# A change to a kernel

A Trainium2 kernel in raw Bass. Each change is traced through the code before it is run; then its result is given, and at the end why.

## The inputs

From the reference program:

~~~python
D_MODEL = 1024
BATCH = 1
SEQ = 512
DEPTH = 1
CHUNK = 64
D_SHORT = D_MODEL
D_CONF = D_MODEL
SHORT_K = 3
CONF_K = 31
D_FF = -(-8 * D_MODEL // (3 * 256)) * 256
N_MOD = 6
EPS = 1e-6
LN_EPS = 1e-5
SPLITS = (D_SHORT, 2 * D_SHORT, 3 * D_SHORT,
          3 * D_SHORT + D_CONF, 3 * D_SHORT + 2 * D_CONF,
          3 * D_SHORT + 2 * D_CONF + D_MODEL)
D_IN = 3 * D_SHORT + 2 * D_CONF + 2 * D_MODEL
DEPTH_2 = 2
N_A_LAYERS = DEPTH_2 // 2
N_B_LAYERS = DEPTH_2 - N_A_LAYERS
GDN_HEADS = 8
GDN_DK = 128
GDN_DV = 128
GDN_QK_WIDTH = GDN_HEADS * GDN_DK
GDN_V_WIDTH = GDN_HEADS * GDN_DV
GDN_CONV = 4
GDN_CHUNK = 64
GDN_IN_WIDTH = 2 * GDN_QK_WIDTH + 2 * GDN_V_WIDTH + 2 * GDN_HEADS
FOX_HEADS = 16
FOX_HD = 64
FOX_WIDTH = FOX_HEADS * FOX_HD
FOX_QBLOCK = 128
KV_WIDTH = 2 * FOX_WIDTH + FOX_HEADS
D_FF_2 = int(math.ceil(8 * D_MODEL / 3 / 256) * 256)
RMS_EPS = 1e-6
_drawn_inputs = setup_inputs
def setup_inputs(seed=0):
    out = dict(first_inputs(seed))
    for name, value in second_inputs(seed + 1).items():
        if name != "x":
            out[name + "_2"] = value
    return out
def setup_inputs(seed=0):
    import zlib
    import numpy as np
    out = dict(_drawn_inputs(seed))
    spreads = {}
    factors = {'conv_conf_b': 6.405, 'conf_ln_g': 4.876, 'conf_ln_b': 8.0}
    for name, (base, spread) in spreads.items():
        noise = np.random.default_rng([zlib.crc32(name.encode()), seed]).standard_normal(out[name].shape)
        drawn = base * np.exp(spread * noise) if base else spread * noise
        out[name] = __import__('jax').numpy.asarray(drawn.astype(out[name].dtype))
    for name, factor in factors.items():
        out[name] = (out[name] * factor).astype(out[name].dtype)
    return out
~~~

## The kernel

This version passes the check below. Parts that the changes do not touch are left out, as marked.

~~~python
from contextlib import ExitStack, contextmanager
import concourse.bass as bass
import numpy as np
from concourse import mybir
F32 = mybir.dt.float32
F32R = mybir.dt.float32r
BF16 = mybir.dt.bfloat16
ACT = mybir.ActivationFunctionType
ALU = mybir.AluOpType
P = 128
D = 1024
T = 512
KT = D // P
DFF = 2816
FT = DFF // P
RING = 4
AHEAD = RING
# ... lines 18 to 20 left out
ADA_COLS = 256
ADA_BUFS = 3
ADA_CHUNKS = 6 * D // ADA_COLS
ADA_FIRST = 2 * D // ADA_COLS
ADA_ON_PE = (0, 2, 4, 6)
ADA_ON_DVE = [k for k in range(ADA_CHUNKS) if k not in ADA_ON_PE]
# ... lines 27 to 33 stand in the diff
    _n += _w
# ... lines 35 to 42 stand in the diff
    _n += _w
UNITS = _n
COUNT = dict(PHASES)
INPUTS = [("h1", 8), ("short", 8), ("conf", 8), ("mixed", 8), ("ffn_x", 8), ("ffn_h", FT),
          ("gdn_x", 8), ("gdn_o", 8), ("ffn_x_a", 8), ("ffn_h_a", FT),
          ("kv_x", 8), ("q_x", 8), ("fox_o", 8), ("ffn_x_b", 8), ("ffn_h_b", FT)]
# ... lines 49 to 52 left out
HEADS, DH = 8, 128
CH = 128
NCH = T // CH
LEVELS = 7
FOX_HEADS, FOX_D = 16, 64
# ... lines 58 to 61 left out
class Steps:
# ... lines 63 to 74 left out
    def step(self, ins):
        ins.then_inc(self.sem, 1)
        self.n += 1
        return self.value()
    def after(self, mark):
        if mark is not None:
            self.eng.wait_ge(self.sem, mark)
    def wait(self):
        self.eng.wait_ge(self.sem, self.value())
# ... lines 84 to 90 stand in the diff
            return nc.alloc_sbuf_tensor_at(name, shape, dt, offset=where)
        place = [-(-nc.sbuf_base // 32) * 32]
        def sb(name, shape, dt=F32):
            t = at(name, place[0], shape, dt)
            place[0] += -(-int(np.prod(shape[1:])) * 4 // 32) * 32
            return t
# ... lines 97 to 100 left out
        XB = place[0]
        x_hi = sb("x_hi", [P, KT, T], F32R)
        x_lo = sb("x_lo", [P, KT, T], F32R)
        par = sb("par", [P, NPARAM])
# ... lines 105 to 107 left out
        ones = sb("ones", [P, P])
# ... lines 109 to 112 left out
        total = sb("total", [P, T])
        square = sb("square", [P, T])
        rstd = sb("rstd", [P, T])
        act_out = sb("act_out", [P, 2, T])
        tmp = sb("tmp", [P, T])
        prod_pad = sb("prod_pad", [P, 3 + T])
# ... lines 119 to 128 stand in the diff
        f_hi = at("f_hi", BIG, [P, FT, T], F32R)
        f_lo = at("f_lo", BIG + FT * T * 4, [P, FT, T], F32R)
        held = at("held", BIG + (2 * FT - 4) * T * 4, [P, 4, T])
# ... lines 132 to 166 left out
        forget_sum = at("forget_sum", XB + 16384, [16, T])
# ... lines 168 to 170 left out
        bank = [ctx.enter_context(nc.psum_tensor(f"bank{b}", [P, T], F32)) for b in range(8)]
# ... lines 172 to 181 left out
        w_used = sem("w_used")
        tail_done = sem("tail_done")
        bank_free = sem("bank_free")
        x_ready = sem("x_ready")
        gated = sem("gated")
        inputs_landed = sem("inputs_landed")
# ... lines 188 to 207 left out
        rstd_joined = sem("rstd_joined")
# ... lines 209 to 215 left out
        tok_pe = sem("tok_pe")
        tok_act = sem("tok_act")
        tok_dve = sem("tok_dve")
        masks_landed = sem("masks_landed")
# ... lines 220 to 241 left out
        forget_copied = sem("forget_copied")
# ... lines 243 to 337 left out
        def _(act):
            st = Steps(act, act_steps)
            def round_unit(u, i=None, per=0):
                if u + (0 if i is None else per) >= UNITS + per * (i is not None):
                    return
                s = u % RING
                if i is None:
                    landed, free = 16 * (u // RING + 1), u - RING + 1
                else:
                    landed, free = i * (16 * per // RING) + 16 * (u // RING + 1), i * per + (u - RING + 1)
                act.wait_ge(raw_landed[s], landed)
                if u >= RING or i is not None:
                    act.wait_ge(w_used, free)
                nc.scalar.activation(w_hi[:, s, :], raw[:, s, :], ACT.Copy).then_inc(w_rounded, 1)
# ... lines 352 to 424 left out
            nc.scalar.activation(silu_c[:], par[:, PCOL["c"]:PCOL["c"] + 8], ACT.Silu).then_inc(silu_c_ready, 1)
            act.wait_ge(inputs_landed, 16)
# ... lines 427 to 432 left out
            def load_ada(k):
                ada_chunk_used(act, k - ADA_BUFS)
                act.dma_start(ada_w[:, k % ADA_BUFS, :, :], ada[k]).then_inc(ada_landed[k % ADA_BUFS], 16)
# ... lines 436 to 439 left out
            with act.Fori(0, 2) as i:
                for j in range(12):
                    if j % 3 == 0:
                        act.wait_ge(w_used, i * 12 + (u0 + j + 1))
                        act.wait_ge(bank_free, i * 12 + (u0 + j + 2))
# ... lines 445 to 447 left out
                    for n in taps_beside(j):
                        m = i + 6
                        weight = conv_weight("conv_conf_w", CONF_K, m, n)
                        if n == 0:
                            act.wait_ge(bank_free, u0 + RING)
                            nc.scalar.activation(tile(UC, m), tile(U, m)[:, 0:T], ACT.Identity, scale=weight,
                                                 bias=par[:, bass.ds(m + PCOL["conv_conf_b"], 1)]
                                                 ).then_inc(tap_scaled, 1)
                        else:
                            act.wait_ge(tap_added, i * (POOL_TAPS - 1) + n)
                            nc.scalar.activation(ada_acc[:, (n - 1) % 2, :], tile(U, m)[:, n:n + T], ACT.Copy,
                                                 scale=weight).then_inc(tap_scaled, 1)
            u0 = FIRST["mix_a"]
            for j in range(16):
                load_ada(ADA_FIRST + j)
                if j % 2 == 1:
                    act.wait_ge(w_used, u0 + j + 1)
                    act.wait_ge(bank_free, u0 + j // 2 * 2 + 2)
# ... lines 466 to 471 left out
            for j in range(8):
                act.wait_ge(w_used, u0 + j + 1)
                act.wait_ge(bank_free, u0 + j + RING)
                nc.scalar.activation(gate[:, j, :], bank[(u0 + j) % RING][:], ACT.Sigmoid).then_inc(bank_free, 1)
                round_unit(u0 + j + AHEAD)
                act.wait_ge(ln_scaled, j + 1)
                nc.scalar.activation(UC[:, j, :], UC[:, j, :], ACT.Silu, scale=pcol("conf_ln_g", j),
                                     bias=pcol("conf_ln_b", j)).then_inc(ln_silu, 1)
# ... lines 480 to 483 left out
            def last_tiles(m0):
                for m in range(m0, m0 + 4):
# ... lines 486 to 491 left out
                    nc.scalar.activation(act_out[:, 1, :], X[:, m, :], ACT.Square, scale=pcol("final_norm_g", m)
                                         ).then_inc(tile_squared, 1)
            mix_squares_ffn(0, "ffn_out", last_tiles)
            round_first("gdn_qkv")
# ... lines 496 to 502 stand in the diff
            nc.scalar.activation(tmp[:], tmp[:], ACT.Exp, scale=-0.5).then_inc(rstd_ready, 1)
            u0 = FIRST["gdn_qkv"]
# ... lines 505 to 514 left out
            def head_rstd_of(r, scale):
                act.wait_ge(sq_summed, r + 1)
                if r >= 2:
                    act.wait_ge(head_rstd_used, r - 1)
                b = act_out[:, r % 2, :]
# ... lines 520 to 542 stand in the diff
            act.wait_ge(w_used, FIRST["gdn_out"])
            act.dma_start(masks_raw[:], consts[:, 2:, :]).then_inc(masks_landed, 16)
            act.wait_ge(bank_free, FIRST["gdn_out"] + RING)
            nc.scalar.activation(z_gate[:], z_gate[:], ACT.Silu).then_inc(z_ready, 1)
            def chunk_copies(p, c, part):
# ... lines 548 to 556 left out
            def head_decays(h):
# ... lines 558 to 560 left out
                nc.scalar.activation(rstd[:], bank[0][:], ACT.Exp).then_inc(decay_row, 1)
                act.wait_ge(diff_ready, h + 1)
                nc.scalar.activation(act_out[:, h % 2, :], square[:], ACT.Exp).then_inc(decay_ready, 1)
# ... lines 564 to 590 left out
            mix_squares_ffn(3, "ffn_out_a", lambda m0: [square_tile(3, m, mix) for m in range(m0, m0 + 4)])
            rstd_of(9, 1.0 / D, eps6, load=False)
            high_parts(4, "kv_norm_2", 0, x_hi)
            round_first("fox_k")
            rstd_of(10, 1.0 / D, eps6, load=False)
            for m in range(KT):
                nc.scalar.activation(q_hi[:, m, :], X[:, m, :], ACT.Copy, scale=pcol("pre_mix_norm_2", 8 + m)
# ... lines 598 to 607 stand in the diff
            round_units("fox_q")
            def copy_prob(s):
                b = s % QB
# ... lines 611 to 616 left out
            for s in range(STEPS + 2):
                h, b = s // QB, s % QB
                if s < STEPS:
# ... lines 620 to 623 left out
                    nc.scalar.activation(prob[s % 2][:, 0:(b + 1) * P], score[s % 2][:, 0:(b + 1) * P], ACT.Exp,
                                         scale=-1.0, bias=q[:, 0:1], accum_out=q[:, 1:2]).then_inc(exp_done, 1)
# ... lines 626 to 631 left out
            mix_squares_ffn(7, "ffn_out_b", lambda m0: [square_tile(7, m, mix) for m in range(m0, m0 + 4)])
            rstd_of(13, 1.0 / D, eps6, load=False)
        @block.tensor
        def _(pe):
# ... lines 636 to 640 left out
            def unit(u, hi, lo, ready, i=None, per=0):
                s = u % RING
                moved = 0 if i is None else i * per
                pe.wait_ge(w_split, moved + (u + 1))
                pe.wait_ge(bank_free, moved + (u + 1))
                for k in range(KT):
                    if ready is not None:
                        pe.wait_ge(x_ready, ready + k + 1)
                    last = product(bank[s][:], s, k, hi, lo, k, k == 0, k == KT - 1)
                last.then_inc(w_used, 1)
            def units(phase, hi, lo, ready, sums=()):
                u0, done = FIRST[phase], 0
                if ready is not None:
                    done = RING
                    for k in range(KT):
                        pe.wait_ge(x_ready, ready + k + 1)
                        for j in range(RING):
                            u = u0 + j
                            if k == 0:
                                pe.wait_ge(w_split, u + 1)
                                pe.wait_ge(bank_free, u + 1)
                            last = product(bank[u % RING][:], u % RING, k, hi, lo, k, k == 0, k == KT - 1)
                            if k == KT - 1:
                                last.then_inc(w_used, 1)
                    for n in sums:
                        sum_over_partitions(n)
# ... lines 667 to 683 stand in the diff
                    for k2 in range(FT // 2 - 2 * half):
                        u = u0 + half * (FT // 2) + k2
                        s = u % RING
                        pe.wait_ge(w_split, u + 1)
                        if k2 == 0:
                            pe.wait_ge(bank_free, u0 + RING)
# ... lines 690 to 696 left out
                        last.then_inc(w_used, 1)
                for u in (u0 + FT - 2, u0 + FT - 1):
                    pe.wait_ge(w_split, u + 1)
                for m in range(4):
                    for u in (u0 + FT - 2, u0 + FT - 1):
# ... lines 702 to 704 left out
                        if m == 3:
                            last.then_inc(w_used, 1)
                    if m < 3:
                        last.then_inc(tail_done, 1)
            def sum_over_partitions(n):
                pe.wait_ge(sum_ready, n)
                b, t = (bank[6], square) if n == 5 else (stat, total)
                nc.tensor.matmul(b[:], ones[:], t[:], start=True, stop=True).then_inc(stat_ready, 1)
# ... lines 713 to 753 left out
            units("gate_b", x_hi, x_lo, None)
            units("conf_out", y_hi, y_lo, 16)
            units("w_o", x_hi, x_lo, 24)
            sum_over_partitions(3)
# ... lines 758 to 767 stand in the diff
                    pe.wait_ge(head_rstd, r - 1)
                nc.tensor.matmul(bank[4 + r % 2][:], ones[:], (square, total)[r % 2][:], start=True, stop=True
# ... lines 770 to 778 stand in the diff
                unit(u0 + j, x_hi, x_lo, None)
                sum_head(2 * j)
                sum_head(2 * j + 1)
            def chunk_part(p, c, part):
                for n in range(2):
                    h, k = 2 * p + n, p * 8 + c * 2 + n
                    slot, cols, b = (p % 2) * 2 + n, slice(c * CH, (c + 1) * CH), bank[n]
                    if part == 0:
# ... lines 787 to 799 left out
                        nc.tensor.matmul(b[:, 3 * P:4 * P], key_dec[slot][:, c, :], new_v_sb[n], start=True,
                                         stop=True).then_inc(chunk_done, 1)
            def products_of(h):
# ... lines 803 to 809 stand in the diff
                if h >= 2 and h % 2 == 0:
                    pe.wait_ge(turned_used, 2 * h)
                    pe.wait_ge(o_copied, 0 if p < 2 else 8 * (p - 1))
                    pe.wait_ge(state_ready, 0 if p < 2 else 10 * (p - 1))
                for c in range(NCH):
# ... lines 815 to 883 left out
            units("gdn_out", og_hi, og_lo, XR["gdn_o"])
            sum_over_partitions(6)
            units("ffn_in_a", x_hi, x_lo, XR["ffn_x_a"], (7,))
            ffn_out("ffn_out_a", XR["ffn_h_a"])
# ... lines 888 to 894 stand in the diff
                    u = u0 + hv * (KT // 2) + k2
                    s = u % RING
                    pe.wait_ge(w_split, u + 1)
                    if k2 == 0:
                        pe.wait_ge(bank_free, u0 + RING)
# ... lines 900 to 906 stand in the diff
                                last = nc.tensor.matmul(b[:], x[:, k, bass.ts(t, P)], w[:, s, bass.ts(kk, T)],
                                                        start=k == 0 and i == 0, stop=k == KT - 1 and i == 2)
# ... lines 909 to 925 stand in the diff
            for s in range(STEPS + 3):
                if s < STEPS:
                    h, b = s // QB, s % QB
# ... lines 929 to 947 left out
                if s >= 3:
# ... lines 949 to 952 left out
                    if b == 0 and h % 2 == 0 and h >= 4:
                        pe.wait_ge(x_ready, XR["fox_o"] + h // 2 - 1)
# ... lines 955 to 965 left out
        def _(dve):
            st = Steps(dve, dve_steps)
            V = nc.vector
            def split(src, hi, lo):
                st.seq(V.tensor_copy(hi, src))
                V.tensor_tensor(lo, src, hi.bitcast(F32), ALU.subtract).then_inc(x_ready, 1)
# ... lines 972 to 977 left out
            def conv_taps(src, dst, odd, name, m, taps, bias=None, first=0, counted=True):
                marks = [None, None]
                for k in range(first, taps):
# ... lines 981 to 987 left out
                    else:
                        ins = V.scalar_tensor_tensor(acc, x, w, acc, ALU.mult, ALU.add)
# ... lines 990 to 993 left out
                ins = V.tensor_tensor(dst, dst, odd, ALU.add)
# ... lines 995 to 998 left out
            def give_back(n):
                V.memset(spare[:, len(given):len(given) + 1], 0.0).then_inc(bank_free, n)
                given.append(n)
            V.memset(eps6[:], 1e-6)
            V.memset(eps5[:], 1e-5).then_inc(bank_free, RING)
            V.memset(U[:, :, 0:CONF_K - 1], 0.0)
            V.memset(prod_pad[:, 0:3], 0.0)
            V.memset(ones[:], 1.0).then_inc(consts_ready, 1)
# ... lines 1007 to 1115 left out
            def layer_norm():
# ... lines 1117 to 1132 left out
                for t in range(KT + 2):
# ... lines 1134 to 1136 left out
                    if 1 <= t <= KT:
# ... lines 1138 to 1143 left out
                        if m >= 1:
                            st.after(squared[m])
                            ins = V.tensor_tensor(total[:], total[:], square[:], ALU.add)
# ... lines 1147 to 1184 left out
            def add_to_residual(banks, when, scale, freed):
                for j in range(KT):
                    dve.wait_ge(w_used, when(j))
                    ins = V.scalar_tensor_tensor(X[:, j, :], banks[j][:], mod[:, scale + j:scale + j + 1],
# ... lines 1189 to 1196 left out
                    else:
                        st.seq(V.tensor_tensor(square[:], X[:, j, :], X[:, j, :], ALU.mult))
                        ins = V.tensor_tensor(total[:], total[:], square[:], ALU.add)
# ... lines 1200 to 1218 left out
            def sum_squares(src, j):
                if j == 0:
                    st.seq(V.tensor_tensor(total[:], src, src, ALU.mult))
                else:
                    st.seq(V.tensor_tensor(square[:], src, src, ALU.mult))
                    ins = V.tensor_tensor(total[:], total[:], square[:], ALU.add)
# ... lines 1225 to 1234 left out
            for j in range(KT):
# ... lines 1236 to 1242 left out
                V.scalar_tensor_tensor(x_lo[:, j, :], X[:, j, :], joint_gain[:, j:j + 1], x_hi[:, j, :].bitcast(F32),
                                       ALU.mult, ALU.subtract).then_inc(x_ready, 1)
                dve.wait_ge(tile_squared, j + 1)
                dve.wait_ge(squares_added, j)
                if j == 0:
                    V.tensor_copy(total[:], act_out[:, 0, :])
                    V.tensor_copy(square[:], act_out[:, 1, :]).then_inc(squares_added, 1)
                elif j < KT - 1:
                    V.tensor_tensor(total[:], total[:], act_out[:, 0, :], ALU.add)
                    V.tensor_tensor(square[:], square[:], act_out[:, 1, :], ALU.add).then_inc(squares_added, 1)
                else:
                    V.tensor_tensor(total[:], total[:], act_out[:, 0, :], ALU.add).then_inc(sum_ready, 1)
                    V.tensor_tensor(square[:], square[:], act_out[:, 1, :], ALU.add).then_inc(sum_ready, 1)
            def ffn_in_scaled(phase, n_rstd, gated0, pair0, ready):
                u1 = FIRST[phase]
                def pairs(i, taken):
                    for j in range(2):
                        a, b = (held[:, 2 * j + n, :] if taken else bank[(u1 + 2 * j + n) % RING][:] for n in range(2))
                        if not taken:
                            dve.wait_ge(w_used, i * 4 + (u1 + 2 * j + 1))
                        V.tensor_tensor(act_out[:, j, :], a, rstd[:], ALU.mult).then_inc(a_scaled, 1)
# ... lines 1264 to 1266 left out
                        else:
                            dve.wait_ge(w_used, i * 4 + (u1 + 2 * j + 2))
                            V.tensor_tensor(tmp[:], b, rstd[:], ALU.mult).then_inc(bank_free, 2)
                            dve.wait_ge(bank_free, i * 4 + (u1 + 2 * j + 2 + RING))
# ... lines 1271 to 1282 left out
            def add_tile_square(k, m):
# ... lines 1284 to 1286 left out
                else:
                    dve.wait_ge(squares_added, 7 * k + m)
                    ins = V.tensor_tensor(total[:], total[:], act_out[:, m % 2, :], ALU.add)
                ins.then_inc(squares_added if m < KT - 1 else sum_ready, 1)
            def residual_and_input(n, k, name, j0, in_name, in_j0, ready, high0):
                dve.wait_ge(rstd_ready, n)
                buf, marks = (tmp, square), {}
                for t in range(KT + 2):
# ... lines 1295 to 1305 left out
                    if 1 <= t <= KT:
                        m = t - 1
                        st.after(marks[m])
                        V.tensor_tensor(X[:, m, :], X[:, m, :], buf[m % 2][:], ALU.add).then_inc(x_new, 1)
# ... lines 1310 to 1320 left out
            def take_mix_units(k, phase):
                u0 = FIRST[phase]
                take_mix(k, [bank[(u0 + j) % RING] for j in range(8)], lambda j: dve.wait_ge(w_used, u0 + j + 1), lambda j: 1)
            def take_mix_ffn(k, phase):
                u2 = FIRST[phase]
                take_mix(k, bank, lambda j: wait_ffn_tile(k // 4 + 1, u2, j), lambda j: FT if j == KT - 1 else 0)
            def take_raw(phase, where):
                for j, t in enumerate(where):
                    dve.wait_ge(w_used, FIRST[phase] + j + 1)
                    V.tensor_copy(t, bank[(FIRST[phase] + j) % RING][:]).then_inc(bank_free, 1)
                dve.wait_ge(bank_free, FIRST[phase] + 2 * RING)
            take_raw("gdn_qkv", [qkv[:, j, :] for j in range(RING)])
            dve.wait_ge(rstd_ready, 4)
            dve.wait_ge(stat_ready, 6)
            st.seq(V.tensor_tensor(tmp[:], bank[6][:], act_out[:, 0, :], ALU.mult))
            V.tensor_tensor(tmp[:], tmp[:], act_out[:, 0, :], ALU.mult).then_inc(rstd_joined, 1)
# ... lines 1337 to 1347 stand in the diff
                                              act_out[:, 0, :], ALU.mult, ALU.mult))
                for j in range(4):
                    m = i * 4 + j
                    if taken:
                        st.seq(V.tensor_tensor(prod_pad[:, 3:], tile(qkv, m), rstd[:], ALU.mult))
                    else:
                        dve.wait_ge(w_used, i * 4 + (u0 + j + 1))
                        V.tensor_tensor(prod_pad[:, 3:], bank[(u0 + j) % RING][:], rstd[:], ALU.mult
                                        ).then_inc(bank_free, 1)
                        dve.wait_ge(bank_free, i * 4 + (u0 + j + 1 + RING))
                    *taps, last = conv_taps(prod_pad, tile(qkv, m), tmp[:], "gdn_conv_2", m, 4, counted=False)
# ... lines 1359 to 1366 left out
            def square_head(r, src):
                if r >= 2:
                    dve.wait_ge(sq_summed, r - 1)
                V.tensor_tensor((square, total)[r % 2][:], src, src, ALU.mult).then_inc(sq_ready, 1)
            u0 = FIRST["gdn_z"]
# ... lines 1372 to 1388 stand in the diff
                    st.seq(V.tensor_scalar(tok[:, 0, :], tok[:, 0, :], 1.0, None, ALU.add))
                    st.seq(V.reciprocal(tok[:, 0, :], tok[:, 0, :]))
# ... lines 1391 to 1397 stand in the diff
                    V.tensor_tensor(tok[:, 7, :], bank[6][:, 96:128], tok[:, 8, :], ALU.subtract
                                    ).then_inc(tok_dve, 1)
                dve.wait_ge(w_used, u0 + j + 1)
                V.tensor_tensor(z_gate[:, j, :], bank[(u0 + j) % RING][:], rstd[:], ALU.mult).then_inc(bank_free, 1)
# ... lines 1402 to 1407 left out
            dve.wait_ge(masks_landed, 32)
            V.tensor_copy(masks[:], masks_raw[:]).then_inc(masks_ready, 1)
            dve.wait_ge(masks_ready, 1)
            dve.wait_ge(tok_act, 3)
# ... lines 1412 to 1425 left out
            def chunk_state(p, c):
                for n in range(2):
                    h, k = 2 * p + n, p * 8 + c * 2 + n
                    dve.wait_ge(o_copied, k + 1)
                    V.scalar_tensor_tensor(state[:, n, :], state[:, n, :], tok[:, 6, c * 8 + h:c * 8 + h + 1],
                                           bank[n][:, 3 * P:4 * P], ALU.mult, ALU.add).then_inc(state_ready, 1)
            sq4 = square[:].rearrange("p (c n) -> p c n", c=NCH)
            def differences(h):
# ... lines 1434 to 1437 left out
                V.tensor_tensor(sq4, sq4, mask4(0), ALU.add).then_inc(diff_ready, 1)
# ... lines 1439 to 1456 left out
                V.scalar_tensor_tensor(outs[h % 2], qkv[:, 16 + h, :], pcol("gdn_out_norm_2", 0), act_out[:, h % 2, :],
                                       ALU.mult, ALU.mult).then_inc(head_rstd_used, 1)
# ... lines 1459 to 1466 left out
            for p in range(HEADS // 2 + 1):
# ... lines 1468 to 1470 left out
                for lv in range(LEVELS):
# ... lines 1472 to 1484 left out
                    if p == HEADS // 2:
# ... lines 1486 to 1488 left out
                        if lv < HEADS // 2 - 1:
                            for h in (2 * lv, 2 * lv + 1):
                                dve.wait_ge(o_copied, 8 * (HEADS // 2 - 1))
                                square_head(16 + h, qkv[:, 16 + h, :])
                    if p < HEADS // 2:
                        for n in range(2):
# ... lines 1495 to 1501 left out
                            else:
                                dve.wait_ge(second_half, p * 12 + (lv - 1) * 2 + n + 1)
                                for t, side in ((inv[n], 0), (inv_t[slot], 1)):
# ... lines 1505 to 1508 left out
                                    ins = V.tensor_tensor(t, t, y, ALU.subtract)
# ... lines 1510 to 1522 left out
            dve.wait_ge(o_copied, 8 * (HEADS // 2))
# ... lines 1524 to 1527 left out
            dve.wait_ge(x_ready, XR["gdn_o"] + HEADS - 2)
# ... lines 1529 to 1539 left out
            for m in range(KT):
                dve.wait_ge(hi_ready, 24 + m + 1)
                V.scalar_tensor_tensor(q_lo[:, m, :], X[:, m, :], pcol("pre_mix_norm_2", 8 + m),
                                       q_hi[:, m, :].bitcast(F32), ALU.mult, ALU.subtract).then_inc(x_ready, 1)
            u0 = FIRST["fox_k"]
# ... lines 1545 to 1562 stand in the diff
                for t in range(QB):
                    V.tensor_scalar(vt[:, t, bass.ts(hv, T)], bank[4 * hv + t][:], tok[:, 12, t:t + 1], None,
                                    ALU.mult).then_inc(v_free, 1)
            dve.wait_ge(v_free, 8)
            give_back(8)
            u0 = FIRST["fox_q"]
            for j in range(8):
                dve.wait_ge(w_used, u0 + j + 1)
                V.scalar_tensor_tensor(qf[:, j, :], bank[(u0 + j) % RING][:], FOX_D ** -0.5, rstd[:],
# ... lines 1572 to 1580 stand in the diff
            def take_heads(t):
                dve.wait_ge(pv_done, 8 * (t + 1))
                o = bank[5 + t % 2][:]
                st.seq(V.tensor_copy(q_hi[:, t, :], o))
                V.tensor_tensor(q_lo[:, t, :], o, q_hi[:, t, :].bitcast(F32), ALU.subtract).then_inc(x_ready, 1)
            for s in range(STEPS + 1):
                if s < STEPS:
                    h, b = s // QB, s % QB
                    e = (b + 1) * P
                    if b == 0:
                        dve.wait_ge(forget_row, h + 1)
                        V.tensor_copy(forget[h % 2][:], bank[7][:]).then_inc(forget_copied, 1)
                        dve.wait_ge(forget_copied, h + 1)
# ... lines 1594 to 1616 left out
            for t in range(KT + 1):
                if t < KT:
                    if t >= 2:
                        dve.wait_ge(out_ready, t - 1)
                    marks[t] = st.step(V.scalar_tensor_tensor(buf[t % 2][:], mix[:, t, :],
                                                              pcol("post_ffn_norm_2", 8 + t), rstd[:],
                                                              ALU.mult, ALU.mult))
                if t >= 1:
                    st.after(marks[t - 1])
                    V.tensor_tensor(X[:, t - 1, :], X[:, t - 1, :], buf[(t - 1) % 2][:], ALU.add
# ... lines 1627 to 1632 stand in the diff
    return np.stack(parts, axis=1).reshape(-1, P, UNIT)
def columns(v, name):
    v = v.reshape(-1, v.shape[-1] // P, P)
    v = v.transpose(2, 1, 0) if "conv_" in name and not name.endswith("_b") or name == "gdn_conv_2" \
        else v.transpose(2, 0, 1)
    return v.reshape(P, -1)
def constant_tiles():
    a, b = np.arange(P)[:, None], np.arange(P)[None, :]
    tiles = [a <= b, a == b, np.where(a <= b, 0.0, -1e30)]
    for lv in range(LEVELS):
        n = 2 ** lv
        tiles.append((a // (2 * n) == b // (2 * n)) & (a // n % 2 == 0) & (b // n % 2 == 1))
    tiles += [a == b, np.where(a >= b, 0.0, -1e30)]
    return np.ascontiguousarray(np.stack([t.astype(np.float32) for t in tiles]).transpose(1, 0, 2))
def kernel(**inputs):
# ... lines 1648 to 1653 left out
    gdn = a["gdn_w_in_2"][0]
    ffn_2 = []
    for n in range(2):
        f = unit_tiles(a["w_ffn_in_2"][n])
        ffn_2.append((paired(f[:FT], f[FT:]), ffn_out_units(a["w_ffn_out_2"][n])))
    weights = np.concatenate([
# ... lines 1660 to 1676 stand in the diff
    program(nc, *args, out)
    r = _run(nc, [arrays], core_ids=[0])
    return r.results[0]["out_t"].T.reshape(1, T, D)
~~~

## The check

Each version is built for the chip and then run in the instruction-level simulator with its race detector on. The run must end, and the outputs must be finite and agree with the reference within bounds. A version can fail by a data race, a semaphore race, a deadlock, NaN or inf, wrong values, a read of memory that it has not written, or a refusal by the build. The simulator fills memory that was never written with NaN and refuses most reads of bytes that still belong to an earlier tile. The race detector takes semaphore waits and drains, with what follows from them, as order. Queue order serves between TensorE's matmuls and transposes, except in the row-tile case below; on another engine it does not order a compute instruction's write after an earlier compute instruction's read, whatever the distance. It also counts as data races, when nothing orders them, two engines on one PSUM bank and 32-partition quadrant, reads included; two matmuls from different row tiles of one tiling mode into one bank and quadrant; and two Pool instructions in which different Q7 cores both read or both write the same 16 partitions, the cores being counted from each operand's start partition. A wait on an engine's compute instruction covers its earlier compute instructions. Most reads of SBUF or PSUM bytes last written under another tensor's name are refused, padding included.

## Change 1, to the kernel above

~~~diff
--- before.py
+++ after.py
@@ -27,7 +27,7 @@
 PARAMS = [("norm_mix_g", 8), ("norm_ffn_g", 8), ("final_norm_g", 8), ("conv_conf_b", 8), ("conf_ln_g", 8),
           ("conf_ln_b", 8), ("c", 8), ("b_ada", 48), ("conv_short_w", 8 * SHORT_K), ("conv_conf_w", 8 * CONF_K),
           ("pre_mix_norm_2", 16), ("post_mix_norm_2", 16), ("pre_ffn_norm_2", 16), ("post_ffn_norm_2", 16),
-          ("kv_norm_2", 8), ("gdn_conv_2", 24 * 4), ("gdn_out_norm_2", 1)]
+          ("kv_norm_2", 8), ("gdn_conv_2", 24 * 4), ("gdn_out_norm_2", 1), ("b_forget_2", 1)]
 PCOL, _n = {}, 0
 for _name, _w in PARAMS:
     PCOL[_name] = _n
@@ -35,8 +35,8 @@
 NPARAM = _n
 PHASES = [("conf_in", 16), ("short_in", 24), ("mix_a", 16), ("gate_b", 8), ("conf_out", 8), ("w_o", 8),
           ("ffn_in", 2 * FT), ("ffn_out", FT),
-          ("gdn_qkv", 24), ("gdn_z", 8), ("gdn_out", 8), ("ffn_in_a", 2 * FT), ("ffn_out_a", FT),
-          ("fox_k", 8), ("fox_v", 8), ("fox_q", 8), ("fox_o", 8), ("ffn_in_b", 2 * FT), ("ffn_out_b", FT)]
+          ("gdn_qkv", 24), ("gdn_ba", 1), ("gdn_z", 8), ("gdn_out", 8), ("ffn_in_a", 2 * FT), ("ffn_out_a", FT),
+          ("fox_k", 8), ("fox_f", 1), ("fox_v", 8), ("fox_q", 8), ("fox_o", 8), ("ffn_in_b", 2 * FT), ("ffn_out_b", FT)]
 FIRST, _n = {}, 0
 for _name, _w in PHASES:
     FIRST[_name] = _n
@@ -84,7 +84,7 @@
     def seq(self, ins):
         self.step(ins)
         self.wait()
-def program(nc, xT, params, weights, ada, small_w, rows, consts, out):
+def program(nc, xT, params, weights, ada, rows, consts, out):
     ctx = ExitStack()
     with ctx:
         def at(name, where, shape, dt=F32):
@@ -119,10 +119,8 @@
         ada_acc = at("ada_acc", place[0], [P, 2, 2 * ADA_COLS])
         place[0] += 4 * ADA_COLS
         tri = at("tri", place[0] - 4 * ADA_COLS, [P, 2, P])
-        small_raw = at("small_raw", place[0] - 4 * ADA_COLS, [P, 2 * KT * 16])
-        small_hi = sb("small_hi", [P, 2, KT, 16], F32R)
-        small_lo = sb("small_lo", [P, 2, KT, 16], F32R)
-        row = sb("row", [P, 32])
+        place[0] += 8 * ADA_COLS
+        row = sb("row", [P, 16])
         tok = sb("tok", [P, 16, NCH * HEADS])
         BIG = place[0]
         assert BIG + BIG_BYTES <= nc.sbuf_usable_end, (BIG, nc.sbuf_usable_end)
@@ -496,7 +494,7 @@
             act.wait_ge(stat_ready, 5)
             st.seq(nc.scalar.activation(act_out[:, 0, :], stat[:], ACT.Ln, bias=eps6[:], scale=1.0 / D))
             nc.scalar.activation(act_out[:, 0, :], act_out[:, 0, :], ACT.Exp, scale=-0.5).then_inc(rstd_ready, 1)
-            act.dma_start(small_raw[:], small_w).then_inc(inputs_landed, 16)
+            act.dma_start(tri[:], consts[:, 0:2, :]).then_inc(masks_landed, 16)
             act.dma_start(row[:], rows.partition_broadcast(P).rearrange("p a b -> p (a b)")).then_inc(inputs_landed, 16)
             act.wait_ge(rstd_joined, 1)
             st.seq(nc.scalar.activation(tmp[:], tmp[:], ACT.Ln, bias=eps6[:], scale=1.0 / D))
@@ -520,23 +518,22 @@
                 st.seq(nc.scalar.activation(b, bank[4 + r % 2][:], ACT.Ln, bias=eps6[:], scale=scale))
                 nc.scalar.activation(b, b, ACT.Exp, scale=-0.5).then_inc(head_rstd, 1)
             tables(LN_EXP)
+            round_unit(FIRST["gdn_ba"] + AHEAD)
             u0 = FIRST["gdn_z"]
-            act.wait_ge(tok_dve, 1)
-            act.dma_start(tri[:], consts[:, 0:2, :]).then_inc(masks_landed, 16)
             for j in range(8):
                 round_unit(u0 + j + AHEAD)
                 if j == 0:
-                    act.wait_ge(tok_dve, 2)
+                    act.wait_ge(tok_dve, 1)
                     nc.scalar.activation(tok[:, 0, :], tok[:, 0, :], ACT.Exp, scale=-1.0)
                     st.seq(nc.scalar.activation(tok[:, 2, :], tok[:, 2, :], ACT.Exp, scale=-1.0))
                     nc.scalar.activation(tok[:, 2, :], tok[:, 2, :], ACT.Ln, bias=ones[:, 0:1])
                     nc.scalar.activation(tok[:, 3, 0:8], row[:, 0:8], ACT.Exp).then_inc(tok_act, 1)
-                if j == 2:
+                if j == 3:
                     act.wait_ge(tok_pe, 2)
                     nc.scalar.activation(tok[:, 5, :], bank[6][:, 64:96], ACT.Exp)
                     nc.scalar.activation(tok[:, 6, :], bank[6][:, 96:128], ACT.Exp).then_inc(tok_act, 1)
-                if j == 4:
-                    act.wait_ge(tok_dve, 4)
+                if j == 5:
+                    act.wait_ge(tok_dve, 3)
                     nc.scalar.activation(tok[:, 7, :], tok[:, 7, :], ACT.Exp).then_inc(tok_act, 1)
                 head_rstd_of(2 * j, 1.0)
                 head_rstd_of(2 * j + 1, 1.0)
@@ -598,10 +595,12 @@
                                      ).then_inc(hi_ready, 1)
             for j in range(RING, 8):
                 round_unit(FIRST["fox_k"] + j + AHEAD)
+            round_unit(FIRST["fox_f"] + AHEAD)
             round_units("fox_v")
-            act.wait_ge(tok_dve, 5)
-            st.seq(nc.scalar.activation(tok[:, 10:12, :], tok[:, 10:12, :], ACT.Exp, scale=-1.0))
-            nc.scalar.activation(tok[:, 10:12, :], tok[:, 10:12, :], ACT.Ln, bias=ones[:, 0:1]).then_inc(tok_act, 1)
+            act.wait_ge(tok_dve, 4)
+            f = square[0:16, :]
+            st.seq(nc.scalar.activation(f, f, ACT.Exp, scale=-1.0))
+            nc.scalar.activation(f, f, ACT.Ln, bias=ones[0:16, 0:1]).then_inc(tok_act, 1)
             act.wait_ge(w_used, FIRST["fox_q"])
             act.wait_ge(tok_pe, 3)
             act.dma_start(masks_raw[:], consts[:, 2:, :]).then_inc(masks_landed, 16)
@@ -667,17 +666,6 @@
                 with pe.Fori(0, COUNT[phase] // RING - done // RING) as i:
                     for j in range(RING):
                         unit(u0 + done + j, hi, lo, None, i, RING)
-            def small(which):
-                for c in range(NCH):
-                    for k in range(KT):
-                        for t, (x, w) in enumerate(((x_hi, small_hi), (x_hi, small_lo), (x_lo, small_hi))):
-                            last = nc.tensor.matmul(bank[6][:, c * 16:(c + 1) * 16], x[:, k, bass.ts(c, P)],
-                                                    w[:, which, k, :], start=k == 0 and t == 0,
-                                                    stop=k == KT - 1 and t == 2)
-                for c in range(NCH):
-                    last = nc.tensor.matmul(bank[6][:, 128 + c:129 + c], rstd[0:1, bass.ts(c, P)], ones[0:1, 0:1],
-                                            start=True, stop=True)
-                return last
             def ffn_out(phase, ready):
                 u0 = FIRST[phase]
                 for half in range(2):
@@ -758,10 +746,8 @@
             units("ffn_in", x_hi, x_lo, 32)
             ffn_out("ffn_out", XR["ffn_h"])
             units("gdn_qkv", x_hi, x_lo, XR["gdn_x"], (4, 5))
+            unit(FIRST["gdn_ba"], x_hi, x_lo, None)
             u0 = FIRST["gdn_z"]
-            pe.wait_ge(tok_dve, 1)
-            pe.wait_ge(rstd_joined, 2)
-            small(0).then_inc(tok_pe, 1)
             def sum_head(r):
                 pe.wait_ge(sq_ready, r + 1)
                 if r >= 2:
@@ -770,9 +756,15 @@
                                  ).then_inc(sq_summed, 1)
             beta, decay, upper, ident = tok[:, 0, :], tok[:, 4, :], tri[:, 0, :], tri[:, 1, :]
             for j in range(8):
-                if j == 2:
-                    pe.wait_ge(tok_dve, 3)
+                if j == 1:
+                    pe.wait_ge(bank_free, u0 + RING)
                     pe.wait_ge(masks_landed, 16)
+                    for c in range(NCH):
+                        last = nc.tensor.matmul(bank[6][:, c * 16:(c + 1) * 16], tmp[0:16, bass.ts(c, P)],
+                                                ident[0:16, 0:16], start=True, stop=True)
+                    last.then_inc(tok_pe, 1)
+                if j == 3:
+                    pe.wait_ge(tok_dve, 2)
                     nc.tensor.matmul(bank[6][:, 64:96], upper, decay, start=True, stop=True)
                     nc.tensor.matmul(bank[6][:, 96:128], ones[:], decay, start=True, stop=True
                                      ).then_inc(tok_pe, 1)
@@ -803,7 +795,7 @@
                 p = h // 2
                 if h == 0:
                     pe.wait_ge(bank_free, FIRST["gdn_out"] + RING)
-                    pe.wait_ge(tok_dve, 4)
+                    pe.wait_ge(tok_dve, 3)
                     pe.wait_ge(head_rstd_used, 16)
                 else:
                     pe.wait_ge(head_taken, h)
@@ -888,7 +880,11 @@
             sum_over_partitions(8)
             units("fox_k", x_hi, x_lo, XR["kv_x"], (9,))
             pe.wait_ge(rstd_ready, 9)
-            small(1).then_inc(tok_pe, 1)
+            unit(FIRST["fox_f"], x_hi, x_lo, None)
+            for c in range(NCH):
+                last = nc.tensor.matmul(bank[6][:, c:c + 1], rstd[0:1, bass.ts(c, P)], ones[0:1, 0:1],
+                                        start=True, stop=True)
+            last.then_inc(tok_pe, 1)
             u0 = FIRST["fox_v"]
             for hv in range(2):
                 for k2 in range(KT // 2):
@@ -900,7 +896,7 @@
                     for t in range(QB):
                         b = bank[4 * hv + t] if 4 * hv + t != 6 else bank[6]
                         if hv == 1 and k2 == 0 and t == 2:
-                            pe.wait_ge(tok_dve, 5)
+                            pe.wait_ge(tok_dve, 4)
                         for kk in range(2):
                             k = 2 * k2 + kk
                             for i, (x, w) in enumerate(((x_hi, w_hi), (x_hi, w_lo), (x_lo, w_hi))):
@@ -909,17 +905,12 @@
                     last.then_inc(w_used, 1)
             pe.wait_ge(x_ready, XR["q_x"] + 8)
             units("fox_q", q_hi, q_lo, None)
-            pe.wait_ge(tok_dve, 6)
             pe.wait_ge(v_free, 8)
-            for c in range(NCH):
-                last = nc.tensor.matmul(bank[7][0:16, bass.ts(c, P)], tok[:, 8:10, :].rearrange(
-                    "p a b -> p (a b)")[:, c * 16:(c + 1) * 16], ident, start=True, stop=True)
-            last.then_inc(tok_pe, 1)
             pe.wait_ge(masks_ready, 2)
             pe.wait_ge(bank_free, FIRST["fox_o"] + RING)
             STEPS = FOX_HEADS * QB
             def forget_on_partitions(h):
-                pe.wait_ge(tok_dve, 7) if h == 0 else pe.wait_ge(forget_copied, h)
+                pe.wait_ge(tok_dve, 6) if h == 0 else pe.wait_ge(forget_copied, h)
                 pick = tri[0:16, 1, h:h + 1].broadcast_to([16, P])
                 nc.tensor.matmul(bank[7][:], pick, forget_sum[:], start=True, stop=True).then_inc(forget_row, 1)
             forget_on_partitions(0)
@@ -1337,11 +1328,6 @@
             dve.wait_ge(rstd_ready, 5)
             V.tensor_tensor(rstd[:], tmp[:], act_out[:, 0, :], ALU.mult).then_inc(rstd_joined, 1)
             dve.wait_ge(rstd_joined, 2)
-            dve.wait_ge(inputs_landed, 48)
-            sh = small_hi[:].rearrange("p a k n -> p (a k n)")
-            st.seq(V.tensor_copy(sh, small_raw[:]))
-            V.tensor_tensor(small_lo[:].rearrange("p a k n -> p (a k n)"), small_raw[:], sh.bitcast(F32),
-                            ALU.subtract).then_inc(tok_dve, 1)
             u0 = FIRST["gdn_qkv"]
             def qkv_round(i, taken):
                 st.seq(V.scalar_tensor_tensor(tile(X, i), tile(X, i), par[:, bass.ds(i + PCOL["final_norm_g"], 1)],
@@ -1372,17 +1358,18 @@
             dt = row[:, 8:16].unsqueeze(1).broadcast_to([P, NCH, HEADS])
             def byhead(n):
                 return tok[:, n, :].rearrange("p (c h) -> p c h", h=HEADS)
+            dve.wait_ge(w_used, FIRST["gdn_ba"] + 1)
+            V.tensor_tensor(tmp[0:16, :], bank[FIRST["gdn_ba"] % RING][0:16, :], rstd[0:16, :], ALU.mult
+                            ).then_inc(bank_free, 1)
+            dve.wait_ge(inputs_landed, 32)
             dve.wait_ge(silu_out, 24)
             square_head(0, qkv[:, 0, :])
             for j in range(8):
                 if j == 0:
                     dve.wait_ge(tok_pe, 1)
                     ba = bank[6][:, 0:64].rearrange("p (c n) -> p c n", n=16)
-                    st.seq(V.tensor_copy(tok[:, 12, 0:4], bank[6][:, 128:132]))
-                    rcol = tok[:, 12, 0:4].unsqueeze(2).broadcast_to([P, NCH, HEADS])
-                    st.seq(V.tensor_tensor(byhead(0), ba[:, :, 0:8], rcol, ALU.mult))
-                    st.seq(V.tensor_tensor(byhead(1), ba[:, :, 8:16], rcol, ALU.mult))
-                    st.seq(V.tensor_tensor(byhead(1), byhead(1), dt, ALU.add))
+                    st.step(V.tensor_copy(byhead(0), ba[:, :, 0:8]))
+                    st.seq(V.tensor_tensor(byhead(1), ba[:, :, 8:16], dt, ALU.add))
                     V.scalar_tensor_tensor(tok[:, 2, :], tok[:, 1, :], -1.0, tok[:, 1, :], ALU.mult, ALU.max).then_inc(tok_dve, 1)
                 if j == 1:
                     dve.wait_ge(tok_act, 1)
@@ -1391,7 +1378,7 @@
                     st.seq(V.scalar_tensor_tensor(tok[:, 1, :], tok[:, 1, :], 0.0, tok[:, 2, :], ALU.max, ALU.add))
                     ea = tok[:, 3, 0:8].unsqueeze(1).broadcast_to([P, NCH, HEADS])
                     V.scalar_tensor_tensor(byhead(4), byhead(1), -1.0, ea, ALU.mult, ALU.mult).then_inc(tok_dve, 1)
-                if j == 3:
+                if j == 4:
                     dve.wait_ge(tok_act, 2)
                     st.seq(V.tensor_copy(tok[:, 8, :], bank[6][:, 64:96]))
                     st.seq(V.scalar_tensor_tensor(tok[:, 9, :], tok[:, 0, :], -1.0, tok[:, 5, :], ALU.mult, ALU.mult))
@@ -1545,18 +1532,18 @@
             for j in range(RING, 8):
                 dve.wait_ge(w_used, u0 + j + 1)
                 V.tensor_tensor(kf[:, j, :], bank[(u0 + j) % RING][:], rstd[:], ALU.mult).then_inc(bank_free, 1)
-            soft, part = (tok[:, n:n + 2, :].rearrange("p a b -> p (a b)") for n in (8, 10))
-            bf = row[:, 16:32].unsqueeze(1).broadcast_to([P, NCH, 16])
+            f, part = tmp[0:16, :], square[0:16, :]
+            dve.wait_ge(w_used, FIRST["fox_f"] + 1)
+            V.tensor_tensor(f, bank[FIRST["fox_f"] % RING][0:16, :], rstd[0:16, :], ALU.mult).then_inc(bank_free, 1)
+            dve.wait_ge(bank_free, FIRST["fox_v"] + RING)
+            st.seq(V.tensor_scalar(f, f, par[0:16, PCOL["b_forget_2"]:PCOL["b_forget_2"] + 1], None, ALU.add))
             dve.wait_ge(tok_pe, 3)
-            st.seq(V.tensor_copy(tok[:, 12, 0:4], bank[6][:, 128:132]))
-            soft3 = soft.rearrange("p (c n) -> p c n", n=16)
-            st.seq(V.tensor_tensor(soft3, bank[6][:, 0:64].rearrange("p (c n) -> p c n", n=16),
-                                   tok[:, 12, 0:4].unsqueeze(2).broadcast_to([P, NCH, 16]), ALU.mult))
-            st.seq(V.tensor_tensor(soft3, soft3, bf, ALU.add))
-            V.scalar_tensor_tensor(part, soft, -1.0, soft, ALU.mult, ALU.max).then_inc(tok_dve, 1)
-            st.seq(V.tensor_scalar(soft, soft, -1.0, 0.0, ALU.mult, ALU.max))
+            V.tensor_copy(tok[:, 12, 0:4], bank[6][:, 0:4])
+            V.scalar_tensor_tensor(part, f, -1.0, f, ALU.mult, ALU.max).then_inc(tok_dve, 1)
+            dve.wait_ge(tok_dve, 4)
+            st.seq(V.tensor_scalar(f, f, -1.0, 0.0, ALU.mult, ALU.max))
             dve.wait_ge(tok_act, 4)
-            V.tensor_tensor(soft, soft, part, ALU.add).then_inc(tok_dve, 1)
+            V.tensor_tensor(f, f, part, ALU.add).then_inc(tok_dve, 1)
             u0 = FIRST["fox_v"]
             for hv in range(2):
                 dve.wait_ge(w_used, u0 + 4 * (hv + 1))
@@ -1572,9 +1559,9 @@
                                        ALU.mult, ALU.mult).then_inc(bank_free, 1)
             dve.wait_ge(masks_landed, 48)
             V.tensor_copy(masks[:], masks_raw[:]).then_inc(masks_ready, 1)
-            dve.wait_ge(tok_pe, 4)
+            dve.wait_ge(tok_dve, 5)
             st.seq(V.memset(square[0:16, :], 1.0))
-            V.tensor_tensor_scan(forget_sum[:], square[0:16, :], bank[7][0:16, :], 0.0, ALU.mult, ALU.add
+            V.tensor_tensor_scan(forget_sum[:], square[0:16, :], tmp[0:16, :], 0.0, ALU.mult, ALU.add
                                  ).then_inc(tok_dve, 1)
             dve.wait_ge(masks_ready, 2)
             STEPS = FOX_HEADS * QB
@@ -1627,6 +1614,8 @@
                                     ).then_inc(out_ready, 1)
 def unit_tiles(w):
     return w.reshape(KT, P, -1, P).transpose(2, 1, 0, 3).reshape(-1, P, UNIT)
+def narrow_unit(w):
+    return unit_tiles(np.pad(w, ((0, 0), (0, P - w.shape[1]))))
 def ffn_out_units(w):
     return w.reshape(FT // 2, 2, P, 2, 4, P).transpose(3, 0, 2, 1, 4, 5).reshape(-1, P, UNIT)
 def paired(*parts):
@@ -1660,17 +1649,18 @@
         paired(vc_u, gl_u), paired(c_u, v_u, b_u), paired(unit_tiles(a["w_short_out"][0]), ga_u), gb_u,
         unit_tiles(a["w_conf_out"][0]), unit_tiles(a["w_o"][0]), paired(ffn[:FT], ffn[FT:]),
         ffn_out_units(a["w_ffn_out"][0]),
-        unit_tiles(gdn[:, :4096]), unit_tiles(a["gdn_w_out_2"][0]), *ffn_2[0],
-        unit_tiles(a["w_kv_2"][:, :1024]),
+        unit_tiles(gdn[:, :3072]), narrow_unit(gdn[:, 4096:]), unit_tiles(gdn[:, 3072:4096]),
+        unit_tiles(a["gdn_w_out_2"][0]), *ffn_2[0],
+        unit_tiles(a["w_kv_2"][:, :1024]), narrow_unit(a["w_kv_2"][:, 2048:]),
         a["w_kv_2"][:, 1024:2048].reshape(4, 2, P, 2, T).transpose(3, 0, 2, 1, 4).reshape(-1, P, UNIT),
         unit_tiles(a["fox_w_q_2"][0]), unit_tiles(a["fox_w_o_2"][0]), *ffn_2[1]])
-    small = np.stack([gdn[:, 4096:], a["w_kv_2"][:, 2048:]]).reshape(2, KT, P, 16).transpose(2, 0, 1, 3)
-    rows = np.concatenate([a["gdn_a_log_2"].ravel(), a["gdn_dt_bias_2"].ravel(), a["b_forget_2"]]).reshape(1, 32)
+    rows = np.concatenate([a["gdn_a_log_2"].ravel(), a["gdn_dt_bias_2"].ravel()]).reshape(1, 16)
+    a["b_forget_2"] = np.pad(a["b_forget_2"], (0, P - FOX_HEADS))
     params = np.concatenate([columns(a[name], name) for name, _ in PARAMS], axis=1)
     ada = np.ascontiguousarray(a["w_ada"][0].reshape(KT, P, ADA_CHUNKS, ADA_COLS).transpose(2, 1, 0, 3))
     arrays = {"x_t": np.ascontiguousarray(a["x"][0].T), "params": np.ascontiguousarray(params),
               "weights": np.ascontiguousarray(weights), "ada": ada,
-              "small_w": np.ascontiguousarray(small.reshape(P, -1)), "rows": rows, "consts": constant_tiles()}
+              "rows": rows, "consts": constant_tiles()}
     nc = _bacc.Bacc("TRN2", target_bir_lowering=False, num_devices=1)
     args = [nc.dram_tensor(n, v.shape, F32, kind="ExternalInput").ap() for n, v in arrays.items()]
     out = nc.dram_tensor("out_t", (D, T), F32, kind="ExternalOutput").ap()
~~~

### Trace

1. Hunks in order.
- PARAMS gains `b_forget_2` (1 column); PHASES gain `gdn_ba` and `fox_f` (1 unit each).
- `small_w` leaves `program`; `small_raw/hi/lo` go, 8*ADA_COLS bytes are skipped, `row` becomes 16 wide.
- ACT: the DMA of `tri` takes the place of `small_raw`'s; `round_unit` for `gdn_ba`; `tok_dve` waits renumbered, with steps moved from j == 2, 4 to j == 3, 5.
- ACT at fox: `round_unit` for `fox_f`, softplus on `square[0:16]`.
- PE: `small` goes; `unit(gdn_ba)`; transposes of `tmp[0:16]` into bank 6 at j == 1, with `tok_pe`; decay sums moved to j == 3.
- PE at fox: `unit(fox_f)`, four one-column matmuls, waits renumbered, transposes into bank 7 removed.
- DVE: small split removed; `tmp[0:16]` is made from the `gdn_ba` bank; j == 0 shortened; j == 3 becomes j == 4; fox softplus on `tmp`/`square`; scan reads `tmp`.
- Host: `narrow_unit`, weight order, `rows`, padded `b_forget_2`.

2. Unit numbers. The phases before `gdn_qkv` total 16+24+16+8+8+8+44+22 = 146. So `gdn_qkv` = 146, `gdn_ba` = 170, `gdn_z` = 171, `gdn_out` = 179, `ffn_in_a` = 187, `ffn_out_a` = 231, `fox_k` = 253, `fox_f` = 261, `fox_v` = 262, `fox_q` = 270, `fox_o` = 278, `ffn_in_b` = 286, `ffn_out_b` = 330, UNITS = 352. Host order is qkv 24, ba 1, z 8, and k 8, f 1, v 8, which matches. The weight-loading and splitting loops are left out, so their bounds cannot be checked.

3. Space. `ada_acc` starts at some A. Previously place was A+1024, and two 1024-byte small tiles put `row` at A+3072. Now A+1024+2048 = A+3072, the same. `row` is 64 bytes, not 128, and `par` (545 to 546 floats, 2180 to 2184 bytes) rounds to 2208 either way. BIG does not grow. `tri` lies at A, where `small_raw` was filled at the same place in ACT's program.

4. Does the ring keep step at unit 170? `round_unit(FIRST["gdn_ba"] + AHEAD)` is unit 174, slot 2, waiting `w_used` >= 171, that is, unit 170 done. The z loop begins with 171+0+4 = 175, so the order stays consecutive. PE's `unit(170)` needs `bank_free` >= 171, that is, 167 banks given back beyond the initial 4, which the qkv rounds supply. DVE's product into `tmp[0:16, :]` raises `bank_free` to 171+4 = 175.

5. PE's j == 1 wait is `bank_free, u0 + RING` = 175, met by that DVE product. Unit 171's bank is freed later on the same DVE program, so 175 names the `tmp` write. `masks_landed` 16 covers `tri`, whose DMA ACT issues before the qkv work. Operands are float32, 16 partitions from 0, output [128, 16]: legal.

6. The neighbours of the moved `tok_pe` increment. It stood before the z loop (`small(0).then_inc(tok_pe, 1)`); it now stands inside trip j == 1. What must PE finish in trip j == 0 first? The body is `unit(u0 + j, ...)`, `sum_head(2 * j)`, `sum_head(2 * j + 1)`.
- unit(171) needs `bank_free` >= 172, already met, and a split weight.
- `sum_head(0)` waits `pe.wait_ge(sq_ready, r + 1)` = 1.
- `sum_head(1)` waits `sq_ready` >= 2. The `head_rstd` wait applies only for r >= 2.

7. Who raises `sq_ready` to 2? In the printed code `square_head` alone increments it, by 1 per call. DVE's program here is contiguous in print: the `tmp` product, `dve.wait_ge(inputs_landed, 32)`, `dve.wait_ge(silu_out, 24)`, `square_head(0, qkv[:, 0, :])`, `for j in range(8):`, `if j == 0:`, `dve.wait_ge(tok_pe, 1)`. Only one call comes before the wait, so `sq_ready` is 1 when DVE stops at `tok_pe` >= 1. The further calls can stand only in the omitted tail of the loop, after the `z_gate` product, or later still. Either place is behind the wait in DVE's program.

8. Could another engine supply the square? `square_head` is defined in the DVE block and uses `V`; its result is what the count means, since `sum_head(r)` waits r + 1 from r = 0. Could another instruction give `tok_pe` = 1? The printed increments on PE are the j == 1 transposes, j == 3 and fox; all follow `sum_head(1)` in PE's program. A wait holds later instructions of that engine, so trip 1 cannot be reached.

9. The cycle in values: PE sits in `sum_head(1)` at `sq_ready` = 1, wanting 2. DVE sits in j == 0 at `tok_pe` = 0, wanting 1. ACT reaches j == 0 of its loop and sits at `act.wait_ge(tok_dve, 1)`, since DVE's `tok_dve` increment follows the same blocked wait. In the earlier version `tok_pe` was raised before PE entered the loop, so DVE could pass j == 0 and square head 1. No data or timing enters into it.

10. Remaining counts, had the loop run. `tok_dve` goes 1 (j 0), 2 (j 1), 3 (j 4), 4 and 5 (fox), 6 (scan). The waits 1, 2, 3, 4, 5, 6 agree. The j == 3 sums need `tok_dve` 2, raised in DVE's trip 1, a trip that needs no later PE trip for that. `inputs_landed` 32 is 16 plus the row DMA. These close.

11. Fox. `fox_f` unit 261 is given back for 262+4 = 266, which DVE waits for as `FIRST["fox_v"] + RING`. `tmp[0:16]` gets the bias by `par[0:16, ...]`, `square[0:16]` is written by DVE before ACT's `tok_dve` 4, and the scan follows `tok_dve` 5. Bank 6's columns 0 to 3 are read before `tok_dve` 4 rises, and PE waits for that before bank 6 is reused. No fault appears in the printed part.

12. Weighing. The loader loops and the tail of DVE's z loop are out of print, but neither can break the cycle: the only squares issued ahead of DVE's wait are printed, and there is one. The stop is certain on every schedule and comes at the first trip of the z loop, ahead of everything in the fox part. The forecast is a deadlock among PE, DVE and ACT.

Verdict before the run: it deadlocks (chance of passing: 4 in 100).

### Result

The version deadlocked.

~~~text
DeadlockException: Deadlock detected!
simulate(): machine quiescent with 30 timeline(s) still parked — deadlock:
  core 0 I-13266: parked on SemWait { wait: SyncWait { sync_type: semaphore, id: 145, ant_name: Some("tok_pe"), wait_mode: sem_ge_imm, wait_value: Some(1), wait_reg: None }, receive_overhead_ns: 7 }
  core 0 I-1386: parked on SemWait { wait: SyncWait { sync_type: semaphore, id: 147, ant_name: Some("tok_dve"), wait_mode: sem_ge_imm, wait_value: Some(1), wait_reg: None }, receive_overhead_ns: 8 }
[cut]
~~~

## Trying a fix

Steps 6 to 9 found it: the `tok_pe` 1 wait is DVE's, the `tok_dve` 1 wait ACT's; the cut hides PE's. PE's transposes must precede `sum_head(1)`. Possibly a second race: the `tmp` product precedes `silu_out` 24, and the lines after the last convolution's read are left out.

~~~diff
--- before.py
+++ after.py
@@ -757,5 +757,5 @@
             beta, decay, upper, ident = tok[:, 0, :], tok[:, 4, :], tri[:, 0, :], tri[:, 1, :]
             for j in range(8):
-                if j == 1:
+                if j == 0:
                     pe.wait_ge(bank_free, u0 + RING)
                     pe.wait_ge(masks_landed, 16)
@@ -1359,9 +1359,9 @@
             def byhead(n):
                 return tok[:, n, :].rearrange("p (c h) -> p c h", h=HEADS)
+            dve.wait_ge(silu_out, 24)
             dve.wait_ge(w_used, FIRST["gdn_ba"] + 1)
             V.tensor_tensor(tmp[0:16, :], bank[FIRST["gdn_ba"] % RING][0:16, :], rstd[0:16, :], ALU.mult
                             ).then_inc(bank_free, 1)
             dve.wait_ge(inputs_landed, 32)
-            dve.wait_ge(silu_out, 24)
             square_head(0, qkv[:, 0, :])
             for j in range(8):
~~~

At j == 0 the transposes need only `bank_free` 175, from the `tmp` product, and `masks_landed` 16, both independent of the squares. `tok_pe` then reaches 1 before `sum_head(1)`, and DVE and ACT go on. The earlier `silu_out` wait needs no later PE or DVE step in print. Bank 6 is idle then. The risk lies in left-out loops over 352 units and in races that the deadlock hid, so a pass is likely but not sure. Chance of passing: 74 in 100.

The patched version passed the check.

The run confirms that the deadlock is gone in the simulator (the patched version was not run on a chip). "must precede" is too strong: `square_head(1)` ahead of DVE's `tok_pe` wait would also break the cycle (not run). The `silu_out` hunk guesses at left-out lines 1359 to 1366; no printed message shows that race. The transposes no longer stand behind unit 171's matmuls.

## Why change 1 failed

An engine's wait holds everything behind it, so an increment must not stand behind a wait that needs its own consumer to move on. The code's waits decide this. Before the change `small(0).then_inc(tok_pe, 1)` stood ahead of the loop, so no head's sum came before it. The Trainium skill's page on debugging hangs names unsatisfiable semaphore waits as a usual cause, so a chip would be expected to hang too (not run).

The trace in hindsight. Steps 6, 7 and 9 decide the case, and they hold: one square is issued where `sum_head(1)` wants two.

Steps 7 and 12 leave the tail of DVE's z loop unseen, but it lies behind the wait. Step 2 leaves the loader loops open. The patched version keeps the unit numbers and passed, so those loops hold in the simulator; steps 10 and 11 are borne out likewise.

The trace did not ask what orders the new `tmp` product after earlier reads of `tmp`. The printed part of the deadlock message names no such race, and the patched version had already moved the `silu_out` wait, so the printed runs leave the need for that hunk unproven.

To carry over. When a semaphore increment moves later in an engine's program, as here from before a loop into a later trip, list the waits that it now stands behind, and check that no increment they need lies, directly or through another engine, behind the consumer's wait on the moved one.
